# A change to a kernel

A Trainium2 kernel in Tile. Each change is traced through the code before it is run; then its result is given, and at the end why.

## The inputs

From the reference program:

~~~python
D_MODEL = 1024
BATCH = 1
SEQ = 512
DEPTH = 1
HEAD_DIM = 64
NA_HEADS = 8
NA_WIDTH = NA_HEADS * HEAD_DIM
NA_ROWS = 8
NA_COLS = 16
GRID_W = 64
DIL_PAIRS = ((128, 1), (512, 4), (2048, 16))
NB_GROUPS = len(DIL_PAIRS)
NB_HEADS_PER_GROUP = 4
NB_HEADS = NB_GROUPS * NB_HEADS_PER_GROUP
NB_WIDTH = NB_HEADS * HEAD_DIM
ALIBI_MAX_EXP = 8.0
LOCAL_QBLOCK = 64
D_FF = 2816
N_IN = 3 * NA_WIDTH + 3 * NB_WIDTH + 2 * D_MODEL
NORM_EPS = 1e-6
ATTN_SCALE = HEAD_DIM ** -0.5
DEPTH_2 = 2
CHUNK = 64
Q_BLOCK = 128
N_MIXERS = 4
GW = D_MODEL // N_MIXERS
HG = GW // HEAD_DIM
CG = GW // HG
DQ = HEAD_DIM // 2
RW_DECAY_RANK = 32
RW_A_RANK = 32
RW_GATE_RANK = 64
RW_GN_EPS = 64e-5
SG_CHUNK = 128
FFN_CONV = 3
ROPE_THETA = 10000.0
EPS = 1e-6
NEG_INF = -1e30
A_SIZES = [GW, GW, GW, RW_DECAY_RANK, RW_A_RANK, RW_GATE_RANK]
B_SIZES = [GW, GW, GW]
C_SIZES = [GW, GW]
D_SIZES = [GW, GW, GW, HG]
GROUP_COLS = [sum(A_SIZES), sum(B_SIZES), sum(C_SIZES), sum(D_SIZES)]
def setup_inputs(seed=0):
    out = dict(first_inputs(seed))
    for name, value in second_inputs(seed + 1).items():
        if name != "x":
            out[name + "_2"] = value
    return out
def setup_inputs(seed=0):
    import zlib
    import numpy as np
    out = dict(_drawn_inputs(seed))
    spreads = {}
    factors = {'ffn2_post_g': 3.532,
     'ada_b_2': 2.67,
     'norm1_g_2': 4.674,
     'norm2_g_2': 4.237,
     'rw_w0_2': 4.168,
     'rw_w_up_2': 4.879,
     'rw_a0_2': 8.0,
     'rw_k_k_2': 200.0,
     'rw_k_a_2': 8.0,
     'rw_ln_g_2': 64.0,
     'rw_ln_b_2': 200.0,
     'df_lam_q1_2': 43.882,
     'df_lam_k1_2': 42.815,
     'df_lam_q2_2': 8.0,
     'df_lam_k2_2': 64.0,
     'df_q_g_2': 8.0,
     'df_k_g_2': 8.0,
     'df_sub_g_2': 200.0,
     'sg_b_2': 23.163,
     'sg_ln_g_2': 35.69,
     'sg_ln_b_2': 64.0,
     'fx_q_g_2': 67.842,
     'fx_k_g_2': 65.933,
     'fx_f_b_2': 34.454,
     'ffn_conv_b_2': 22.806}
    for name, (base, spread) in spreads.items():
        noise = np.random.default_rng([zlib.crc32(name.encode()), seed]).standard_normal(out[name].shape)
        drawn = base * np.exp(spread * noise) if base else spread * noise
        out[name] = jnp.asarray(drawn.astype(out[name].dtype))
    for name, factor in factors.items():
        out[name] = (out[name] * factor).astype(out[name].dtype)
    return out
~~~

## The kernel

This version passes the check below. Parts that the changes do not touch are left out, as marked.

~~~python
import math
from contextlib import ExitStack
import numpy as np
import concourse.bass as bass
import concourse.tile as tile
from concourse import mybir
F32 = mybir.dt.float32
F32R = mybir.dt.float32r
AF = mybir.ActivationFunctionType
ALU = mybir.AluOpType
AX = mybir.AxisListType
P = 128
T = 512
H = 256
DFF = 2816
NEG = -1.0e30
def chunks(n, per):
    k = -(-n // per)
    return [n // k + (j < n % k) for j in range(k)]
CW = 1568
class Prog:
    def __init__(s, nc, tc, ctx, i):
        s.nc, s.tc, s.i = nc, tc, i
        E = ctx.enter_context
        s.cp = E(tc.tile_pool(name="const", bufs=1))
        s.xp = E(tc.tile_pool(name="xp", bufs=1))
        s.ap = E(tc.tile_pool(name="act", bufs=36))
        s.op = E(tc.tile_pool(name="out", bufs=30))
        s.wp = E(tc.tile_pool(name="w", bufs=22))
        s.rp = E(tc.tile_pool(name="raw", bufs=4))
        s.ep = E(tc.tile_pool(name="e", bufs=4))
        s.tp = E(tc.tile_pool(name="tmp", bufs=5))
        s.mp = E(tc.tile_pool(name="mini", bufs=10))
        s.dp = E(tc.tile_pool(name="ada", bufs=2))
        s.pp = E(tc.tile_pool(name="ps", bufs=7, space=bass.MemoryType.PSUM))
        s.sp = E(tc.tile_pool(name="sps", bufs=4, space=bass.MemoryType.PSUM))
        s.qp = E(tc.tile_pool(name="qps", bufs=2, space=bass.MemoryType.PSUM))
        s.dtp = E(tc.tile_pool(name="diltab", bufs=2))
        s.rsp = E(tc.tile_pool(name="rsp", bufs=1))
        s.vp = E(tc.tile_pool(name="vec", bufs=1))
        s.zp = E(tc.tile_pool(name="scratch", bufs=1, space=bass.MemoryType.DRAM))
# ... lines 42 to 44 left out
        s.call, s.cn = s.cp.tile([P, CW], F32, name="consts"), 0
        s.off = {}
    def const(s, w):
        s.cn += w
        return s.call[:, s.cn - w:s.cn]
    def act(s, dt=F32):
        s.n += 1
        return s.ap.tile([P, T], dt, tag="a", name=f"a{s.n}")
    def oact(s, dt=F32):
        s.n += 1
        return s.op.tile([P, T], dt, tag="o", name=f"o{s.n}")
    def tmp(s):
        s.n += 1
        return s.tp.tile([P, T], F32, tag="t", name=f"t{s.n}")[:, :H]
    def tm(s):
        return s.e()[:, :H] if s.half else s.tmp()
    def raw(s):
        s.n += 1
        return s.rp.tile([P, T], F32, tag="raw", name=f"raw{s.n}")
    def e(s):
        s.n += 1
        return s.ep.tile([P, T], F32, tag="e", name=f"e{s.n}")
    def ne(s):
        s.n += 1
        return s.ep.tile([P, T], F32, tag="n", name=f"n{s.n}", bufs=4)
    def mini(s, w=1):
        s.n += 1
        return s.mp.tile([P, 16], F32, tag="m", name=f"m{s.n}")[:, :w]
    def one_col(s):
        s.n += 1
        return s.mp.tile([P, 1], F32, tag="c", name=f"c{s.n}", bufs=24)
    def ps(s):
        s.n += 1
        return s.pp.tile([P, T], F32, tag="g", name=f"g{s.n}")
    def rps(s):
        s.n += 1
        return s.qp.tile([P, T], F32, tag="r", name=f"r{s.n}")
    def sps(s):
        s.n += 1
        return s.sp.tile([P, T], F32, tag="s", name=f"s{s.n}")
    def split(s, hi, lo, src):
        s.nc.scalar.copy(out=hi, in_=src)
        s.nc.vector.tensor_tensor(out=lo, in0=src, in1=hi.bitcast(F32), op=ALU.subtract)
    def split_act(s, t, new):
        hi, lo = new(F32R), new(F32R)
        s.split(hi[:], lo[:], t[:])
        return hi, lo
    def load_w(s, name, ksizes, cols=P):
# ... lines 93 to 96 left out
        for kc in ksizes:
            for w in chunks(kc, T // cols):
# ... lines 99 to 102 left out
                hi = s.wp.tile([P, T], F32R, tag="w", name=f"hi{s.n}")
                lo = s.wp.tile([P, T], F32R, tag="w", name=f"lo{s.n}")
# ... lines 105 to 108 left out
        return out
    def mm3(s, o, ws, xs, c0=0, c1=T, first=True, last=True):
        mm = s.nc.tensor.matmul
        n = len(ws)
        for k in range(n):
            wh, wl = ws[k]
            xh, xl = xs[k]
            mm(o, wh, xh[:, c0:c1], start=(first and k == 0), stop=False)
            mm(o, wh, xl[:, c0:c1], start=False, stop=False)
            mm(o, wl, xh[:, c0:c1], start=False, stop=(last and k == n - 1))
    def vecs(s, name, eng=None):
        d = s.i[name]
        t = s.const(d.shape[1])
        s.later((eng or s.nc.sync).dma_start(out=t, in_=d))
        return t
    def after(s, later, earlier):
        s.tc.add_manual_dep(later.ins, earlier.ins.name, mybir.DependencyInfo(mybir.DependencyClass.NoSync, mybir.DependencyReason.DATA), reason="order")
    def pair(s, first, second):
        a = first()
        s.after(second(), a)
    def later(s, dma):
        if s.hold is not None:
            s.after(dma, s.hold)
    def ln_exp(s):
        s.tc.keep_in_program_order(s.nc.scalar.preload_act_table_set("natural_log_exp_and_others"))
# ... lines 134 to 141 left out
        nc.scalar.activation(l, v, AF.Ln, bias=s.eps)
        nc.scalar.activation(l, l, AF.Exp, scale=-0.5, bias=s.lnc)
# ... lines 144 to 146 left out
    def sq_add(s, acc, src, first, eng=None):
        nc = s.nc
        if first:
            nc.scalar.activation(acc, src, AF.Square)
        else:
            q = (s.e() if src.shape[1] > H else s.tm())[:, :src.shape[1]]
            nc.scalar.activation(q, src, AF.Square)
            (eng or nc.vector).tensor_tensor(out=acc, in0=acc, in1=q, op=ALU.add)
    def sq(s, src):
        q = (s.e() if src.shape[1] > H else s.tm())[:, :src.shape[1]]
        s.nc.scalar.activation(q, src, AF.Square)
        return q
    def rs_tile(s):
        s.n += 1
        return s.rsp.tile([P, T], F32, tag="rs", name=f"rs{s.n}")
    def split_hi(s, hl, src, g, c0, c1):
        s.nc.scalar.activation(hl[0][:, c0:c1], src, AF.Copy, scale=g)
    def split_lo(s, hl, src, g, c0, c1):
        s.nc.vector.scalar_tensor_tensor(out=hl[1][:, c0:c1], in0=src, scalar=g, in1=hl[0][:, c0:c1].bitcast(F32), op0=ALU.mult, op1=ALU.subtract)
    def scaled_split(s, hl, src, g, c0, c1):
        s.split_hi(hl, src, g, c0, c1)
        s.split_lo(hl, src, g, c0, c1)
    def new_h(s):
        return [(s.act(F32R), s.act(F32R)) for _ in range(8)]
    def out_gemm(s, name, ksizes, a, tail, nsplit, nxt, bg=None):
        nc = s.nc
        f, last = [], []
# ... lines 174 to 201 left out
    def preload(s, *names):
        s.ready += [s.load_w(n, [8]) for n in names]
    def first_ws(s, names):
        if not s.ready:
            s.preload(*names)
        r, s.ready = s.ready, []
        return r
    def first_group(s, ws, ps, h):
        mm = s.nc.tensor.matmul
        for c in (0, H):
            for k in range(8):
                hh, hl = h[k][0][:, c:c + H], h[k][1][:, c:c + H]
                for w, p in zip(ws, ps):
                    o = p[:, c:c + H]
                    mm(o, w[k][0], hh, start=(k == 0), stop=False)
                    mm(o, w[k][0], hl, start=False, stop=False)
                    mm(o, w[k][1], hh, start=False, stop=(k == 7))
# ... lines 219 to 221 left out
        def evac(j, pg, pu):
            t = s.e()[:, :T]
            nc.vector.tensor_tensor(out=t, in0=pg, in1=rs, op=ALU.mult)
            nc.scalar.activation(t, t, AF.Silu)
            nc.gpsimd.tensor_tensor(out=t, in0=t, in1=rs, op=ALU.mult)
            t2 = s.e()[:, :T]
            nc.vector.tensor_tensor(out=t2, in0=pu, in1=t, op=ALU.mult)
            al_ = s.oact if 8 <= j < 20 else s.act
            ah, al = al_(F32R), al_(F32R)
            s.split(ah[:], al[:], t2)
            a.append((ah, al))
# ... lines 233 to 273 left out
        mm = s.nc.tensor.matmul
        ps = [s.ps() for _ in views]
# ... lines 276 to 287 left out
    def mix1(s, h, rs, tail, nxt):
        nc = s.nc
        mm = nc.tensor.matmul
        nat = [lambda t, j=j: t[:, j * P:(j + 1) * P] for j in range(4)]
        mod4 = [lambda t, b=b: t[:, b::4] for b in range(4)]
        def to_act(lst):
            def f(m, p):
                t = s.act()
                nc.vector.tensor_tensor(out=t, in0=p, in1=rs, op=ALU.mult)
                lst.append(t)
            return f
        def to_tok(lst, j0):
            def f(m, p):
                nc.scalar.activation(lst[m], p, AF.Copy, scale=rst[:, j0 + m:j0 + m + 1])
            return f
        def rs_tok():
            p = s.sps()
            for j in range(8):
                mm(p[:, j:j + 1], (nat + mod4)[j](rs), s.ident[:, 0:1], start=True, stop=True)
            t = s.const(8)
            nc.vector.tensor_copy(out=t, in_=p[:, :8])
            return t
        q, k = [], []
        def q_blocks(m, p):
            t = s.act()
            tok = "p (r i c) -> p r i c"
            nc.vector.tensor_tensor(out=t.rearrange("p (i r c) -> p r i c", i=4, r=8), in0=p.rearrange(tok, i=4, r=8), in1=rs.rearrange(tok, i=4, r=8), op=ALU.mult)
            q.append(t)
# ... lines 316 to 344 left out
        banks = [(s.sps(), s.sps()), (s.sps(), s.sps()), (s.rps(), s.rps())]
        par = 0
        for hp in range(4):
# ... lines 348 to 362 left out
            for i in range(4):
                Ss = banks[par % 3]
                par += 1
                def scores(hh):
                    lo, up = 64 * hh, 64 * hh + 64
                    kv = k[hp][lo:up].rearrange("p (r c) -> p r c", c=64)[:, :, c0s[i]:c0s[i] + 32]
                    return mm(Ss[hh][:, :256], q[hp][lo:up, i * P:(i + 1) * P], kv, start=True, stop=True)
# ... lines 370 to 383 left out
                O = Ss[1]
                def values(hh, hf):
                    hd = 2 * hp + hh
                    return mm(O[64 * hh:64 * hh + 64, :P], win[i][hf][:, hd * 64:hd * 64 + 64], pt[:, hh * 256 + hf * P:hh * 256 + (hf + 1) * P], start=(hf == 0), stop=(hf == 1))
# ... lines 388 to 393 left out
        for jp in range(2):
# ... lines 395 to 397 left out
            for b in range(4):
                s.n += 1
                tab = s.dtp.tile([P, 1536], F32, tag="dt", name=f"dt{s.n}")
# ... lines 401 to 405 left out
                def scores(g, hh):
                    lo, up, Sa, Sb, _, _ = hs[hh]
                    return mm(Sa if g == 0 else Sb[:, (g - 1) * P:g * P], qk[2 * g][lo:up, b::4], qk[1][lo:up, :] if g == 0 else qk[2 * g + 1][lo:up, b::4], start=True, stop=True)
# ... lines 409 to 428 left out
                O = S1[1]
                def values(g, j, hh):
                    lo, up, _, _, e, e2 = hs[hh]
                    hd = (2 * jp + hh) * 64
                    if g == 0:
                        return mm(O[lo:up, :P], v0[j][:, hd:hd + 64], e[:, j * P:(j + 1) * P], start=(j == 0), stop=(j == 3))
                    hd += (g - 1) * 256
                    return mm(O[lo:up, g * P:(g + 1) * P], v12[b][:, hd:hd + 64], e2[:, (g - 1) * P:g * P], start=True, stop=True)
# ... lines 437 to 442 left out
        def gate(m, p):
            t = s.oact() if m < 10 else s.act()
            nc.vector.tensor_tensor(out=t, in0=p, in1=rs, op=ALU.mult)
            nc.scalar.activation(t, t, AF.Tanh, scale=0.5)
            gates.append(t)
# ... lines 448 to 470 left out
    def ada_steps(s, l):
# ... lines 472 to 475 left out
        for m in range(48):
            s.n += 1
            ch = s.dp.tile([P, 2 * T], F32, tag="ada", name=f"ada{s.n}")
# ... lines 479 to 489 left out
    def run_some(s, gen, n):
        if gen is None:
            return
        for _ in range(n):
            if next(gen, s) is s:
                return
    def merge(s, *gens):
        gens = list(gens)
        while gens:
            for g in list(gens):
                if next(g, s) is s:
                    gens.remove(g)
    def norm_h(s, x, h, r, G, sh, c0, c1):
        nc = s.nc
        ts = [None] * 8
        for k in range(9):
            if k < 8:
                ts[k] = s.tm()
                nc.vector.scalar_tensor_tensor(out=ts[k], in0=x[k][:, c0:c1], scalar=G[:, k:k + 1], in1=r, op0=ALU.mult, op1=ALU.mult)
                nc.scalar.activation(h[k][0][:, c0:c1], ts[k], AF.Identity, bias=sh[:, k:k + 1])
            if k:
                j = k - 1
                nc.vector.scalar_tensor_tensor(out=h[j][1][:, c0:c1], in0=ts[j], scalar=sh[:, j:j + 1], in1=h[j][0][:, c0:c1].bitcast(F32), op0=ALU.add, op1=ALU.subtract)
    def out_gemm2(s, name, ksizes, a, x, gv, tail, nsplit, nxt, bg=None, order=None):
        nc = s.nc
        last = []
        acc = s.ne()
        def evac(m, p, c0, c1):
            xm = x[m][:, c0:c1]
            nc.vector.scalar_tensor_tensor(out=xm, in0=p, scalar=gv[:, m:m + 1], in1=xm, op0=ALU.mult, op1=ALU.add)
            if tail is None:
                nc.sync.dma_start(out=s.out[m * P:(m + 1) * P, c0:c1], in_=xm)
            else:
                if m < 7:
                    s.sq_add(acc[:, c0:c1], xm, m == 0, nc.gpsimd if c1 - c0 == T else nc.vector)
                else:
                    accs.append(s.sq(xm))
# ... lines 527 to 577 left out
        ps = [s.ps() for _ in range(4)]
# ... lines 579 to 616 left out
        for _ in range(3):
# ... lines 618 to 624 left out
    def layer(s, l, x, h, tail, nxt, bg_ffn):
        nc = s.nc
        mm = nc.tensor.matmul
        V = s.load_vec(l)
# ... lines 629 to 631 left out
        def shift(m, p):
            t = s.oact()
            nc.scalar.activation(t, p, AF.Copy, scale=V["omu"][:, m:m + 1])
            nc.vector.scalar_tensor_tensor(out=t[:, 1:], in0=p[:, :T - 1], scalar=V["mu"][:, m:m + 1], in1=t[:, 1:], op0=ALU.mult, op1=ALU.add)
            lst, j = dest[m]
            lst[j] = t
            if m == 0:
                s.rw_gates(V, t)
            if m in (1, 2):
                s.rw_keys(V, t, m - 1)
# ... lines 642 to 646 left out
        def evu(m, p):
            nc.scalar.copy(out=uC[m], in_=p)
        def ev2(j, p):
            nc.scalar.copy(out=vC[j], in_=p)
# ... lines 651 to 663 left out
        def norm(m, p, gq, gk, ones, n):
            t = s.act()
            nc.scalar.activation(t, p, AF.Copy, scale=V[gq if m < 2 else gk])
            sq = s.ne()
            nc.scalar.activation(sq, p, AF.Square)
            v = p
            mm(v, s.c[ones], sq, start=True, stop=True)
            r = s.ne()
            s.rsqrt(v, n, r, sq)
            return t, r, sq
        def evD(m, p):
            t, r, _ = norm(m, p, "xqg", "xkg", "bo64", "D")
            for hh in range(2):
                x, lo, ot = s.act(), 64 * hh, 64 - 64 * hh
                (nc.gpsimd if hh else nc.vector).tensor_tensor(out=x[lo:lo + 64], in0=t[lo:lo + 64], in1=r[lo:lo + 64], op=ALU.mult)
                if m < 2:
                    one = ot + 32 * m
                    nc.gpsimd.memset(x[ot:ot + 64], 0.0)
                    nc.gpsimd.memset(x[one:one + 1], 1.0)
                qkD.append(x)
# ... lines 684 to 687 left out
        def ev1(j, p):
            nc.scalar.copy(out=vD[j], in_=p[:, :256])
            nc.vector.tensor_tensor(out=lf[:, 4 * j:4 * j + 4], in0=p[:, 256:260], in1=V["fb"], op=ALU.add)
# ... lines 691 to 694 left out
        cos, sin = s.rs_tile(), s.wp.tile([P, T], F32, tag="w", name=f"sin{s.n}")
# ... lines 696 to 698 left out
        def evB(m, p):
            t, r, t2 = norm(m, p, "qg", "kg", "bo32", "B")
            nc.gpsimd.tensor_tensor(out=t2, in0=t, in1=sin, op=ALU.mult)
            nc.vector.stream_shuffle(t2, t2, [16 + f for f in range(16)] + list(range(16)))
            nc.gpsimd.tensor_tensor(out=t, in0=t, in1=cos, op=ALU.mult)
            nc.gpsimd.tensor_tensor(out=t, in0=t, in1=t2, op=ALU.add)
            nc.vector.tensor_tensor(out=t, in0=t, in1=r, op=ALU.mult)
            (qB if m < 2 else kB).append(t)
# ... lines 707 to 711 left out
        vB = [vb2[j // 2][:, j % 2 * 256:j % 2 * 256 + 256] for j in range(4)]
        s.proj_b(f"wvB{l}", 256, h, nat, lambda j, p: nc.scalar.copy(out=vB[j], in_=p))
        for n, _ in enumerate(s.mix_b(l, V, qB, kB, vB, y)):
# ... lines 715 to 724 left out
        def t1(accs, c):
            if c == 0:
                s.h2 = s.new_h()
            r = s.tm()
            s.hold = s.rsq(accs, r)
            s.norm_h(x, s.h2, r, s.G[l, 1], s.mod[l][:, 24:32], c, c + H)
        s.out_gemm2(f"wo{l}", [8], y, x, s.mod[l][:, 16:24], t1, 4, [f"up{l}"] * 4, order=(0, 1, 4, 5, 2, 3, 6, 7))
        s.ffn2(s.h2, l, x, V, tail, nxt, bg_ffn)
    def load_vec(s, l):
        nc = s.nc
        t = s.vp.tile([P, T], F32, tag="vec", name=f"vec{l}")[:, :sum(w for _, w in VEC2) - 17]
        s.later(nc.sync.dma_start(out=t, in_=s.i["vec2"][l, :, 17:]))
        d = s.vp.tile([P, 64], F32, tag="der", name=f"der{l}")
# ... lines 738 to 755 left out
        es = d[:, 15:17]
# ... lines 757 to 763 left out
        V["wc"] = s.vp.tile([P, 16], F32, tag="wc", name=f"wc{l}")
# ... lines 765 to 767 left out
        mm = nc.tensor.matmul
# ... lines 769 to 774 left out
        for ft in range(2):
# ... lines 776 to 785 left out
    def rw_keys(s, V, k, ft):
        sq = s.oact()
        s.nc.scalar.activation(sq, k, AF.Square, scale=V["kk"][:, ft:ft + 1])
        s.ksq[ft] = sq
    def rw_prep(s, V, x, k, r, v):
        nc = s.nc
        mm = nc.tensor.matmul
# ... lines 793 to 796 left out
        for ft in range(2):
# ... lines 798 to 804 left out
            for ch in range(8):
                cc = slice(ch * 64, ch * 64 + 64)
                nc.vector.tensor_tensor_scan(out=c[:, cc], data0=s.onew, data1=ld[:, cc], initial=0.0, op0=ALU.add, op1=ALU.add)
            em = ld
            act(em, c, AF.Exp, scale=-C2)
            act(c, c, AF.Exp, scale=C2)
            wc = V["wc"][:, 8 * ft:8 * ft + 8]
            nc.gpsimd.tensor_copy(out=wc, in_=c[:, 63::64])
            k2 = s.oact()
            s.last_act = act(k2, al, AF.Identity, scale=V["kah"][:, fc], bias=V["kac"][:, fc])
            tt(out=k2, in0=k2, in1=k[ft], op=ALU.mult)
            kn = rs
            stt(out=kn, in0=k[ft], scalar=V["kk"][:, fc], in1=rs, op0=ALU.mult, op1=ALU.mult)
            stt(out=al, in0=al, scalar=1.0, in1=kn, op0=ALU.add, op1=ALU.mult)
            KR, BK = [], []
            for hf in range(2):
                cc = slice(hf * H, hf * H + H)
                kr = s.oact()
                krv = kr.rearrange("p (c j t) -> p c j t", c=4, j=2)
# ... lines 824 to 830 left out
                    def half(t):
                        return t[:, cc].rearrange("p (u q t) -> p u q t", u=2, q=2)[:, :, q]
# ... lines 833 to 840 left out
            pb = s.rps()
            mm(pb, s.c["bo64"], rk, start=True, stop=True)
            bo = s.oact()
            tt(out=bo, in0=pb, in1=v[ft], op=ALU.mult)
            R["bonus"].append(bo)
    def rw_mix(s, V, y):
        nc = s.nc
        mm, tr = nc.tensor.matmul, nc.tensor.transpose
        tt, act = nc.vector.tensor_tensor, nc.scalar.activation
        R = s.rw
        bank = s.rps
        g8 = "p (g c) -> p g c"
        def chunk(lst, ft, ch):
            return lst[ft][ch // 4][:, ch % 4 * P:ch % 4 * P + P]
        N = [s.oact() for _ in range(2)]
        for hh in range(2):
            lo = 64 * hh
            p = bank()
            for u in range(4):
                for ft in range(2):
                    for q in range(2):
                        kr, bk = chunk(R["KR"], ft, 2 * u + q), chunk(R["BK"], ft, 2 * u + q)
                        c = u * P + ft * 64
                        mm(p[64 * q:64 * q + 64, c:c + 64], kr[lo:lo + 64, :64], bk[lo:lo + 64, 64 - 64 * q:128 - 64 * q], start=True, stop=True)
            for w in range(2):
                tt(out=N[w].rearrange(g8, g=8)[:, hh::2], in0=p[:, w * H:w * H + H].rearrange(g8, g=4), in1=s.c["nmask"].unsqueeze(1).broadcast_to([P, 4, 64]), op=ALU.mult)
        A, B = s.oact(), s.oact()
        Nc, pr, Nb, X = A[:, :H], A[:, H:].rearrange("p (i j) -> p i j", i=16), B[:, :H], B[:, H:]
        for w in range(2):
            t = s.oact()
            nc.gpsimd.tensor_tensor(out=t.rearrange(g8, g=8), in0=N[w].rearrange(g8, g=8), in1=s.c["m16"].unsqueeze(1).broadcast_to([P, 8, 64]), op=ALU.mult)
            nc.vector.tensor_reduce(out=Nc[:, P * w:P * w + P].rearrange("p (g j) -> p g j", g=8), in_=t.rearrange("p (g b j) -> p g j b", g=8, b=4), axis=AX.X, op=ALU.add)
        dn = s.zp.tile([16, P, 16], F32, tag="dn", name=f"dn{s.n}")
# ... lines 874 to 878 left out
        for i in range(1, 16):
            tt(out=pr[:, :i, :i], in0=X3[:, :i, :i], in1=N3[:, i, :i].unsqueeze(2).broadcast_to([P, i, i]), op=ALU.mult)
            nc.vector.tensor_reduce(out=X3[:, i, :i], in_=pr[:, :i, :i].rearrange("p j c -> p c j"), axis=AX.X, op=ALU.add, negate=True)
        XT = s.oact()
        nc.vector.tensor_copy(out=XT[:, :H].rearrange("p (j i) -> p i j", j=16), in_=X3)
        dx = s.zp.tile([2, 16, P, 16], F32, tag="dx", name=f"dx{s.n}")
# ... lines 885 to 907 left out
        Xn, Xt = [], []
        m16 = s.c["m16"].rearrange("p (b j) -> p b j", b=4).unsqueeze(1).broadcast_to([P, 8, 4, 16])
        for j, (lst, eng) in enumerate(((Xn, nc.gpsimd), (Xt, nc.vector))):
            for w in range(2):
                t = s.oact()
                eng.tensor_tensor(out=t.rearrange("p (g b j) -> p g b j", g=8, b=4), in0=cx[:, j * H + P * w:j * H + P * w + P].rearrange("p (g j) -> p g j", g=8).unsqueeze(2).broadcast_to([P, 8, 4, 16]), in1=m16, op=ALU.mult)
                lst.append(t)
        def blocks(p, a, b):
            for g in range(8):
                for q in range(2):
                    r, c = slice(64 * q, 64 * q + 64), slice(g * 64, g * 64 + 64)
                    mm(p[r, c], a[r, c], b[r, c], start=True, stop=True)
        for lev in range(2):
            ts = []
            for w in range(2):
                p = bank()
                blocks(p, N[w], Xt[w])
                t = s.oact()
                tt(out=t.rearrange(g8, g=8), in0=p.rearrange(g8, g=8), in1=s.c[f"lev{lev}"].unsqueeze(1).broadcast_to([P, 8, 64]), op=ALU.mult)
                ts.append(t)
            ps = []
# ... lines 929 to 938 left out
        AT = []
        def make_at(u):
            AT.append([])
            for hh in range(2):
                lo = 64 * hh
                p = bank()
                for q in range(2):
                    for ft in range(2):
                        kr, bk = chunk(R["KR"], ft, 2 * u + q), chunk(R["BK"], ft, 2 * u + q)
                        c = q * 256 + ft * P
                        mm(p[:, c:c + P], bk[lo:lo + 64], kr[lo:lo + 64], start=True, stop=True)
                a = s.oact()
                tt(out=a.rearrange("p (h c) -> p h c", h=4), in0=p.rearrange("p (h c) -> p h c", h=4), in1=s.c["atmask"].unsqueeze(1).broadcast_to([P, 4, P]), op=ALU.mult)
                AT[u].append(a)
        make_at(0)
# ... lines 954 to 956 left out
        S = None
        Sb = []
        St = s.vp.tile([P, T], F32, tag="St", name=f"St_{s.n}")
# ... lines 960 to 962 left out
        for ch in range(8):
            u, q = ch // 2, ch % 2
            bt = BKt[u][:, q * 256:q * 256 + 256]
            at = [AT[u][hd % 2][:, q * 256 + hd // 2 * P:q * 256 + hd // 2 * P + P] for hd in range(4)]
            vr = slice(64 * q, 64 * q + 64)
            br = slice(64 - 64 * q, 128 - 64 * q)
            w2 = s.oact()
            sv, U = w2[:, :H], w2[:, H:]
# ... lines 971 to 973 left out
            for hd in range(4):
                mm(p[vr, hd * 64:hd * 64 + 64], at[hd][:, :64], sv[:, hd * 64:hd * 64 + 64], start=(hd == 0), stop=(S is None and hd == 3))
            if S is not None:
                for ft in range(2):
                    mm(p[vr, ft * P:ft * P + P], chunk(R["KR"], ft, ch)[:, :64], S[:, ft * P:ft * P + P], start=False, stop=(ft == 1))
            nc.scalar.copy(out=U[vr], in_=p[vr, :256])
            for hd in range(4):
                gc = (u % 2 * 4 + hd) * 64
                mm(p[br, hd * 64:hd * 64 + 64], Xt[u // 2][vr, gc:gc + 64], U[vr, hd * 64:hd * 64 + 64], start=True, stop=True)
            act(sv[br], p[br, :256], AF.Copy, scale=-0.5)
            if ch < 7:
                S2 = Sb[ch % 2]
                if S is not None:
                    for ft in range(2):
                        c = slice(ft * P, ft * P + P)
                        nc.gpsimd.tensor_scalar(out=Sw[:, c], in0=S[:, c], scalar1=V["wc"][:, 8 * ft + ch:8 * ft + ch + 1], scalar2=1.0, op0=ALU.mult, op1=ALU.mult)
                for ft in range(2):
                    c = ft * P
                    mm(p[:, 256 + c:256 + c + P], bt[:, c:c + P], sv[:, c:c + P], start=True, stop=True)
                for ft in range(2):
                    for lo in (0, 64):
                        r, c = slice(lo, lo + 64), slice(ft * P + lo, ft * P + lo + 64)
                        pc = p[r, 256 + ft * P + lo:256 + ft * P + lo + 64]
                        wc = V["wc"][r, 8 * ft + ch:8 * ft + ch + 1]
                        if S is None:
                            nc.vector.tensor_scalar(out=S2[r, c], in0=pc, scalar1=wc, scalar2=None, op0=ALU.mult)
                        else:
                            nc.vector.scalar_tensor_tensor(out=S2[r, c], in0=pc, scalar=wc, in1=Sw[r, c], op0=ALU.mult, op1=ALU.add)
            py = bank()
            for hd in range(4):
                lo, c = hd % 2 * 64, hd // 2 * 64
                mm(py[lo:lo + 64, c:c + 64], sv[:, hd * 64:hd * 64 + 64], at[hd][:, 64:], start=(hd < 2), stop=(S is None and hd >= 2))
            if S is not None:
                for ft in range(2):
                    mm(py[:, ft * 64:ft * 64 + 64], S[:, ft * P:ft * P + P], chunk(R["KR"], ft, ch)[:, 64:], start=False, stop=(ft == 1))
            for j in range(2):
                nc.scalar.copy(out=yT[j][:, ch * 64:ch * 64 + 64], in_=py[:, 64 * j:64 * j + 64])
            S = S2
# ... lines 1012 to 1017 left out
        for _ in s.rw_post(V, y, H, T):
            pass
    def rw_post(s, V, y, c0, c1):
        nc = s.nc
        mm = nc.tensor.matmul
        tt = nc.vector.tensor_tensor
        R = s.rw
        cc = slice(c0, c1)
        for ft in range(2):
            fc = slice(ft, ft + 1)
            yt = R["y"][ft][:, cc]
            p = s.rps()[:, :c1 - c0]
            mm(p, s.c["bo64"], yt, start=True, stop=True)
            nc.vector.scalar_tensor_tensor(out=yt, in0=p, scalar=-1.0 / 64, in1=yt, op0=ALU.mult, op1=ALU.add)
            yield
# ... lines 1033 to 1035 left out
            p = s.rps()[:, :c1 - c0]
            mm(p, s.c["bo64"], sq, start=True, stop=True)
            s.rsqrt(p, "A", r, sq)
            yield
            tt(out=yt, in0=yt, in1=r, op=ALU.mult)
            nc.scalar.activation(yt, yt, AF.Identity, scale=V["lng"][:, fc], bias=V["lnb"][:, fc])
            nc.gpsimd.tensor_tensor(out=yt, in0=yt, in1=R["bonus"][ft][:, cc], op=ALU.add)
            p = s.rps()[:, :c1 - c0]
            mm(p, V["lr"][64:, ft * P:ft * P + P], R["x"][64:, cc], start=True, stop=True)
            tt(out=yt, in0=p, in1=yt, op=ALU.mult)
            y[ft] = R["y"][ft]
            yield
    def forget(s, lf, kx):
        nc = s.nc
        mm = nc.tensor.matmul
        ts, tt = nc.vector.tensor_scalar, nc.vector.tensor_tensor
        t, n = s.mini(16), s.mini(16)
        nc.vector.scalar_tensor_tensor(out=t, in0=lf, scalar=-1.0, in1=lf, op0=ALU.mult, op1=ALU.max)
        nc.scalar.activation(t, t, AF.Exp, scale=-1.0)
        nc.scalar.activation(t, t, AF.Ln, bias=1.0)
        nc.vector.scalar_tensor_tensor(out=n, in0=lf, scalar=0.0, in1=t, op0=ALU.min, op1=ALU.subtract)
        p = s.sps()
        mm(p[:, :16], s.c["tri"], n, start=True, stop=True)
        mm(p[:, 16:32], s.ones, n, start=True, stop=True)
        F = s.mini(16)
        o = s.mini(16)
        ts(out=o[:, :12], in0=p[:, 16:28], scalar1=-1024.0, scalar2=None, op0=ALU.mult)
        ts(out=F, in0=p[:, :16], scalar1=-1.0, scalar2=None, op0=ALU.mult)
        for j in range(1, 4):
            if j > 1:
                tt(out=o[:, 4 * j - 4:4 * j], in0=o[:, 4 * j - 4:4 * j], in1=o[:, 4 * j - 8:4 * j - 4], op=ALU.add)
            tt(out=F[:, 4 * j:4 * j + 4], in0=F[:, 4 * j:4 * j + 4], in1=o[:, 4 * j - 4:4 * j], op=ALU.add)
        fx = s.ne()
        nc.gpsimd.memset(fx, 0.0)
        fv, f3 = fx.rearrange("p (j r) -> p j r", j=4), F.rearrange("p (j h) -> p j h", j=4)
        for hh in range(2):
            nc.gpsimd.tensor_copy(out=fv[:, :, 64 - 64 * hh:128 - 64 * hh:32], in_=f3[:, :, hh::2])
        p = s.sps()
        for j in range(4):
            nc.tensor.transpose(p[:, j * P:j * P + P], fx[:, j * P:j * P + P], s.ident)
        for ft in range(2):
            for hh in range(2):
                ot = 64 - 64 * hh
                nc.scalar.copy(out=kx[2 * ft + hh][ot:ot + 64], in_=p[ot:ot + 64])
    def att_tail(s, S, e, pt, W, v, hd, o, ri):
        nc = s.nc
        for c in range(W // P):
            nc.tensor.transpose(S[:, c * P:c * P + P], e[:, c * P:c * P + P], s.ident)
        s.par = (s.par + 1) % 6
        if s.par:
            nc.scalar.copy(out=pt[:, :W], in_=S[:, :W])
        else:
            nc.vector.tensor_copy(out=pt[:, :W], in_=S[:, :W])
        for c in range(W // P):
            nc.tensor.matmul(S[:, :64], pt[:, c * P:c * P + P], v[c][:, hd * 64:hd * 64 + 64], start=(c == 0), stop=(c == W // P - 1))
        return nc.scalar.activation(o, S[:, :64], AF.Copy, scale=ri)
    def masked(s, e, S, mask, m):
        W = S.shape[1]
        s.nc.vector.tensor_tensor_reduce(out=e, in0=S, in1=mask[:, T - W:], op0=ALU.add, op1=ALU.min, scale=-1.0, scalar=1e30, accum_out=m)
    def apart(s, q, i, n, t):
        mk = s.mk[:, n - 2:2 * n - 2].unsqueeze(2).broadcast_to([P, n, P])
        s.nc.gpsimd.tensor_tensor(out=t.rearrange("p (n c) -> p n c", n=n), in0=q[:, i * P:i * P + P].unsqueeze(1).broadcast_to([P, n, P]), in1=mk, op=ALU.mult)
    def mix_d(s, V, q, k, vD, y):
        nc = s.nc
        mm = nc.tensor.matmul
        ys = q[0], q[2]
        y[6], y[7] = ys
        for i in ID:
            W = P * (i + 1)
            for ft in range(2):
                st = s.mini(6)
                Ss, es = [], []
                for hh in range(2):
                    S, e = s.sps(), s.e()
                    mm(S[:, :W], q[2 * ft + hh][:, i * P:i * P + P], k[2 * ft + hh][:, :W], start=True, stop=True)
                    m = st[:, hh:hh + 1]
                    s.masked(e[:, :W], S[:, :W], s.dmask, m)
                    nc.scalar.activation(e[:, :W], e[:, :W], AF.Exp, scale=-1.0, bias=m, accum_out=st[:, 2 + hh:3 + hh])
                    Ss.append(S)
                    es.append(e)
                nc.vector.reciprocal(st[:, 4:6], st[:, 2:4])
                for hh in range(2):
                    S, e = Ss[hh], es[hh]
                    nc.gpsimd.tensor_scalar(out=e[:, :W], in0=e[:, :W], scalar1=st[:, 4 + hh:5 + hh], scalar2=1.0, op0=ALU.mult, op1=ALU.mult)
                    for c in range(i + 1):
                        nc.tensor.transpose(S[:, c * P:c * P + P], e[:, c * P:c * P + P], s.ident)
                    nc.scalar.copy(out=e[:, :W], in_=S[:, :W])
                O = Ss[1]
                def values(hh, c):
                    hd = (2 * ft + hh) * 64
                    return mm(O[64 * hh:64 * hh + 64, :P], vD[c][:, hd:hd + 64], es[hh][:, c * P:c * P + P], start=(c == 0), stop=(c == i))
                for c in range(i + 1):
                    s.pair(lambda: values(1, c), lambda: values(0, c))
                nc.scalar.copy(out=ys[ft][:, i * P:i * P + P], in_=O[:, :P])
                yield
    def mix_b(s, l, V, q, k, vB, y):
        nc = s.nc
        mm = nc.tensor.matmul
        ts = nc.vector.tensor_scalar
        for ft in range(2):
            o = s.act()
            for i in IB:
                W = P * (i + 1)
                st = s.mini(16)
                es, Ss = [], []
                qx = s.act()
                s.apart(q[ft], i, 4, qx)
                for hh in range(2):
                    S = s.ps()
                    Ss.append(S)
                    for mp in range(2):
                        if mp:
                            S = S[:, W:] if 2 * W <= T else s.ps()
                        e, x = s.act(), 2 * hh + mp
                        mm(S[:, :W], qx[:, x * P:x * P + P], k[ft][:, :W], start=True, stop=True)
                        j = 2 * mp + hh
                        m = st[:, j:j + 1]
                        s.masked(e[:, :W], S[:, :W], s.bmask, m)
                        nc.scalar.activation(e[:, :W], e[:, :W], AF.Exp, scale=-1.0, bias=m, accum_out=st[:, 4 + j:5 + j])
                        es.append(e)
                c = st[:, 12:14]
                nc.vector.reciprocal(st[:, 8:12], st[:, 4:8])
                nc.vector.tensor_tensor(out=c, in0=st[:, 10:12], in1=st[:, 4:6], op=ALU.mult)
                ts(out=c, in0=c, scalar1=V["nlam"], scalar2=1.0e35, op0=ALU.mult, op1=ALU.min)
                ts(out=c, in0=c, scalar1=-1.0e35, scalar2=None, op0=ALU.max)
                for hh in range(2):
                    e, e2 = es[2 * hh], es[2 * hh + 1]
                    nc.vector.scalar_tensor_tensor(out=e[:, :W], in0=e2[:, :W], scalar=c[:, hh:hh + 1], in1=e[:, :W], op0=ALU.mult, op1=ALU.add)
                    x = s.att_tail(Ss[hh], e, e2, W, vB, 2 * ft + hh, o[:, i * P + hh * 64:i * P + hh * 64 + 64], st[:, 8 + hh:9 + hh])
                    if ft == 1 and i == IB[LATE]:
                        s.late_b = x
                    yield
            sq = s.act()
            ts(out=o, in0=o, scalar1=1.0e30, scalar2=-1.0e30, op0=ALU.min, op1=ALU.max)
            nc.scalar.activation(sq, o, AF.Square, scale=2.0 ** -40)
            ss = s.mini(8)
            nc.vector.tensor_reduce(out=ss, in_=sq.rearrange("p (h d) -> p h d", h=8), axis=AX.X, op=ALU.add)
            ts(out=ss, in0=ss, scalar1=1.0 / 64, scalar2=1e-6 * 2.0 ** -80, op0=ALU.mult, op1=ALU.add)
            r = s.tiny_rsqrt(ss, 8, 3.4028234e38 * 2.0 ** -86)
            ts(out=r, in0=r, scalar1=2.0 ** -40, scalar2=None, op0=ALU.mult)
            o3 = o.rearrange("p (h d) -> p h d", h=8)
            nc.vector.tensor_tensor(out=o3, in0=o3, in1=r.unsqueeze(2).broadcast_to([P, 8, 64]), op=ALU.mult)
            p = s.sps()
            for i in range(4):
                nc.tensor.transpose(p[:, i * P:i * P + P], o[:, i * P:i * P + P], s.ident)
            y[2 + ft] = s.act()
            nc.scalar.activation(y[2 + ft], p, AF.Copy, scale=V["subg"])
            yield
    def mix_c(s, l, V, u, v, y):
        nc = s.nc
        mm = nc.tensor.matmul
        wt = s.e()
        nc.sync.dma_start(out=wt, in_=s.i["sg_w"][l])
        tab = s.tmp()
        nc.sync.dma_start(out=tab, in_=s.i["sg_b"][l])
        nc.gpsimd.tensor_tensor(out=wt.rearrange("p (g i) -> p g i", g=4), in0=wt.rearrange("p (g i) -> p g i", g=4), in1=s.c["tri"].unsqueeze(1).broadcast_to([P, 4, P]), op=ALU.mult)
        st, mv = s.mini(6), None
        mvs, vv = s.mini(8), s.mini(4)
        for j in range(4):
            st = s.mini(6)
            nc.vector.bn_stats(out=st, in_=v[j])
            nc.vector.bn_aggr(out=mvs[:, 2 * j:2 * j + 2], in_=st)
        nc.vector.tensor_scalar(out=vv, in0=mvs[:, 1::2], scalar1=1e-6, scalar2=None, op0=ALU.add)
        r = s.tiny_rsqrt(vv, 4)
        for j in range(4):
            nc.vector.tensor_scalar(out=v[j], in0=v[j], scalar1=mvs[:, 2 * j:2 * j + 1], scalar2=r[:, j:j + 1], op0=ALU.subtract, op1=ALU.mult)
        p = s.sps()
        mm(p, s.ones, wt, start=True, stop=True)
        for g in range(4):
            rows, c = slice(g % 2 * 64, g % 2 * 64 + 64), slice(g // 2 * P, g // 2 * P + P)
            t = s.mini()
            nc.vector.tensor_scalar(out=t[rows], in0=V["sglnb"][rows, g // 2:g // 2 + 1], scalar1=1024.0, scalar2=None, op0=ALU.mult)
            nc.vector.scalar_tensor_tensor(out=tab[rows, c], in0=p[rows, g * P:g * P + P], scalar=t[rows], in1=tab[rows, c], op0=ALU.mult, op1=ALU.add)
        for ft in range(2):
            p = s.sps()
            for g in (2 * ft, 2 * ft + 1):
                rows = slice(g % 2 * 64, g % 2 * 64 + 64)
                for j in range(4):
                    mm(p[rows, j * P:j * P + P], v[j][:, g * 64:g * 64 + 64], wt[:, g * P:g * P + P], start=True, stop=True)
            t = s.e()
            t3 = "p (j i) -> p j i"
            nc.vector.scalar_tensor_tensor(out=t.rearrange(t3, j=4), in0=p.rearrange(t3, j=4), scalar=V["sglng"][:, ft:ft + 1], in1=tab[:, ft * P:ft * P + P].unsqueeze(1).broadcast_to([P, 4, P]), op0=ALU.mult, op1=ALU.add)
            nc.gpsimd.tensor_tensor(out=u[ft], in0=t, in1=u[ft], op=ALU.mult)
            y[4 + ft] = u[ft]
RSQ = {"D": (64, 1e-6), "B": (32, 1e-6), "A": (64, 64e-5)}
PESQ = (0,)
DN = (0, 2, 1, 2)
LATE = 1
IB = (0, 2, 1, 3)
ID = (1, 0, 3, 2)
VEC2 = [("mu", 7), ("w0", 2), ("a0", 2), ("kk", 2), ("ka", 2), ("rk", 2), ("lng", 2), ("lnb", 2), ("qg", 1), ("kg", 1), ("xqg", 1), ("xkg", 1), ("sglng", 2), ("sglnb", 2), ("fb", 4), ("subg", 1), ("conv", 132), ("convb", 44), ("lr", 256)]
C2 = ["bo64", "bo32", "atmask", "lev0", "lev1", "tri", "m16", "nmask"]
C2R = ["dmask", "bmask"]
V1 = ["ffn1_pre_g", "ffn1_post_g", "mix_pre_g", "mix_post_g", "ffn2_pre_g", "ffn2_post_g"]
def program(nc, tc, i, out):
    with ExitStack() as ctx:
# ... lines 1232 to 1242 left out
        s.eps, s.one, s.lnc = s.k["eps"], s.k["one"], s.k["lnc"]
        s.ones = s.const(P)
        nc.vector.memset(s.ones, 1.0 / 1024)
        x = [s.xp.tile([P, T], F32, name=f"x{k}") for k in range(8)]
# ... lines 1247 to 1258 left out
        st = {}
        def consts():
            s.va = s.vecs("va")
            s.cs = s.dp.tile([P, 2 * T], F32, tag="c", name="silu_c", bufs=1)
# ... lines 1263 to 1266 left out
            for n in C2:
                w = 64 if n in ("nmask", "lev0", "lev1", "m16") else P
                s.c[n] = mats[:, o:o + w]
                o += w
            s.mk = mats[:, o:o + 6]
            cm = s.cp.tile([P, 2 * T], mybir.dt.bfloat16, name="masks")
            for j in range(2):
                t = s.e()
                s.later(nc.sync.dma_start(out=t, in_=i["matsr"][:, j * T:j * T + T]))
                nc.scalar.copy(out=cm[:, j * T:j * T + T], in_=t)
            s.dmask, s.bmask = cm[:, :T], cm[:, T:]
        s.par = 0
        s.onew = s.const(64)
# ... lines 1280 to 1282 left out
        def tail(post_g, pre_g):
            def fn(f, accs, c, e):
                r = s.tm()
                s.rsq(accs, r)
                if c == 0:
                    st["h"] = s.new_h()
                    if pre_g is not None:
                        st["rs"] = s.rs_tile()
                xs = [t[:, c:e] for t in x]
                us = [None] * 8
                def upd(k):
                    us[k] = s.tm()
                    eng = nc.gpsimd if k % 2 else nc.vector
                    eng.tensor_tensor(out=us[k], in0=f[k][:, c:e], in1=r, op=ALU.mult)
                upd(0)
                upd(1)
                for k in range(8):
                    if k + 2 < 8:
                        upd(k + 2)
                    nc.vector.scalar_tensor_tensor(out=xs[k], in0=us[k], scalar=g[post_g][:, k:k + 1], in1=xs[k], op0=ALU.mult, op1=ALU.add)
                    if pre_g is not None:
                        s.split_hi(st["h"][k], xs[k], g[pre_g][:, k:k + 1], c, e)
                        if k:
                            s.split_lo(st["h"][k - 1], xs[k - 1], g[pre_g][:, k - 1:k], c, e)
                if pre_g is not None:
                    s.split_lo(st["h"][7], xs[7], g[pre_g][:, 7:8], c, e)
                if pre_g is None and c in PESQ:
                    a2 = [lambda k=k: s.sq(xs[k]) for k in range(8)]
                else:
                    a2 = s.ne() if c else s.e()
                    a2 = [a2[:, :H], a2[:, H:]] if c else [a2[:, :H]]
                    for k in range(7):
                        b = k % len(a2)
                        s.sq_add(a2[b], xs[k], k < len(a2), nc.gpsimd if b or not c else nc.vector)
                    a2.append(s.sq(xs[7]))
                if pre_g is None:
                    r = s.tm()
                    s.rsq(a2, r)
# ... lines 1321 to 1331 left out
        def start(j):
            if j == 0:
                return w0
            if j == 2:
                return consts()
            acc = s.ne()
            for k in range(8):
                s.sq_add(acc, x[k], k == 0, nc.gpsimd)
            for c in (0, H):
                s.hold = s.rsq([acc[:, c:c + H]], rs[:, c:c + H])
            return [s.load_w(n, [8]) for n in ("f1_g", "f1_u")]
# ... lines 1343 to 1345 left out
        def t2(accs, c):
            if c == 0:
                st["h"] = s.new_h()
            r = s.tm()
            s.hold = s.rsq(accs, r)
            s.norm_h(x, st["h"], r, s.G[1, 0], s.mod[1][:, 0:8], c, c + H)
        s.layer(0, x, st["h"], t2, ["wA1"] * 4, s.ada_steps(1))
        s.layer(1, x, st["h"], None, [], None)
def pack_a(w, ks):
    kd, m = w.shape
    w4 = w.reshape(kd // P, P, m // P, P)
    parts = []
    for j in range(m // P):
        k = 0
        for kc in [c for kc in ks for c in chunks(kc, 4)]:
            parts.append(w4[k:k + kc, :, j].transpose(1, 0, 2).reshape(-1))
            k += kc
    return np.concatenate(parts)
def pack_b(w):
    kd, n = w.shape
    per = T // n
    return np.ascontiguousarray(w.reshape(kd // P // per, per, P, n).transpose(0, 2, 1, 3)).reshape(-1)
def col(v):
    return np.asarray(v).reshape(-1, P).T
def na_tables(rpb):
# ... lines 1371 to 1373 left out
    cc = np.clip(np.arange(48)[None, None, :] - 16 - c[:, None, None], -15, 15) + 15
    bias = rpb[:, rr, cc].reshape(8, P, 384)
    masks = np.zeros((3, P, 8, 32), np.float32)
    for j, (i, c0) in enumerate(((0, 0), (1, 8), (3, 32))):
# ... lines 1378 to 1381 left out
        masks[j] = np.where(ok, 0, NEG)[:, None, :]
    return np.ascontiguousarray(bias), masks.reshape(3, P, 256)
def dil_tables():
    slopes = np.exp2(-8.0 * (np.arange(12, dtype=np.float32) + 1.0) / 12).astype(np.float32)
# ... lines 1386 to 1396 left out
def consts2():
# ... lines 1398 to 1408 left out
    c["dmask"] = np.where(Cc <= R, 0.0, NEG)
    c["bmask"] = np.where(Cc // 64 <= R // 64, 0.0, NEG)
    c["m16"] = r64 // 16 == c64 // 16
    c["nmask"] = 0.5 * (np.arange(64)[None, :] < (i % 64)[:, None])
    mk = np.concatenate([R // 64 == j for j in range(2)] + [R // 32 == j for j in range(4)], axis=1)
    mats = np.concatenate([np.asarray(c[n], np.float32) for n in C2] + [mk.astype(np.float32)], axis=1)
    matsr = np.concatenate([np.concatenate([np.zeros((P, T - P)), c[n]], axis=1) for n in C2R], axis=1).astype(np.float32)
    inv = (1.0 / (np.float32(10000.0) ** (np.arange(0, 32, 2, dtype=np.float32) / np.float32(32)))).astype(np.float32)
# ... lines 1417 to 1419 left out
def rep(v):
    return np.broadcast_to(np.asarray(v).reshape(1, -1), (P, np.asarray(v).size))
def prepare2(a, f):
    f["c"] = rep(a["c_2"][0])
# ... lines 1424 to 1427 left out
    for l in range(2):
        va += [col(a["norm1_g_2"][l]), col(a["norm2_g_2"][l]), col(a["ada_b_2"][l])]
        v = {
            "mu": col(a["rw_mu_2"][l][perm]), "w0": col(a["rw_w0_2"][l]), "a0": col(a["rw_a0_2"][l]), "kk": col(a["rw_k_k_2"][l]),
            "ka": col(a["rw_k_a_2"][l]), "rk": col(a["rw_r_k_2"][l].reshape(-1)), "lng": col(a["rw_ln_g_2"][l]), "lnb": col(a["rw_ln_b_2"][l]),
            "qg": col(np.tile(a["df_q_g_2"][l], 4)), "kg": col(np.tile(a["df_k_g_2"][l], 4)),
            "xqg": col(np.tile(a["fx_q_g_2"][l], 2)), "xkg": col(np.tile(a["fx_k_g_2"][l], 2)),
            "sglng": col(a["sg_ln_g_2"][l]), "sglnb": col(a["sg_ln_b_2"][l]), "fb": rep(a["fx_f_b_2"][l]), "subg": col(np.tile(a["df_sub_g_2"][l], 2)),
# ... lines 1436 to 1439 left out
        vec2.append(np.concatenate([v[n] for n, _ in VEC2], axis=1))
# ... lines 1441 to 1444 left out
        B, C, D = w[:, 896:1664], w[:, 1664:2176], w[:, 2176:2948]
# ... lines 1446 to 1480 left out
def kernel(**inputs):
# ... lines 1482 to 1486 left out
    for n, t in f.items():
        arrays[f"in_{n}"] = t
        aps[n] = nc.dram_tensor(f"in_{n}", t.shape, mybir.dt.from_np(t.dtype), kind="ExternalInput").ap()
    out = nc.dram_tensor("out", (1024, T), F32, kind="ExternalOutput").ap()
# ... lines 1491 to 1495 left out
~~~

## The check

Each version is built for the chip and then run in the instruction-level simulator with its race detector on. The run must end, and the outputs must be finite and agree with the reference within bounds. A version can fail by a data race, a semaphore race, a deadlock, NaN or inf, wrong values, a read of memory that it has not written, or a refusal by the build. The simulator fills memory that was never written with NaN and refuses most reads of bytes that still belong to an earlier tile. Tile gives a tile its slot at its first write; tiles of one tag take their slots in the order in which the code first writes them, while other ready work may be reordered; a deadlock over slots is found when the kernel is built.

## Change 1, to the kernel above

~~~diff
--- before.py
+++ after.py
@@ -1137,22 +1137,22 @@
             for i in IB:
                 W = P * (i + 1)
                 st = s.mini(16)
-                es, Ss = [], []
-                qx = s.act()
-                s.apart(q[ft], i, 4, qx)
-                for hh in range(2):
-                    S = s.ps()
-                    Ss.append(S)
-                    for mp in range(2):
-                        if mp:
-                            S = S[:, W:] if 2 * W <= T else s.ps()
-                        e, x = s.act(), 2 * hh + mp
-                        mm(S[:, :W], qx[:, x * P:x * P + P], k[ft][:, :W], start=True, stop=True)
-                        j = 2 * mp + hh
-                        m = st[:, j:j + 1]
-                        s.masked(e[:, :W], S[:, :W], s.bmask, m)
-                        nc.scalar.activation(e[:, :W], e[:, :W], AF.Exp, scale=-1.0, bias=m, accum_out=st[:, 4 + j:5 + j])
-                        es.append(e)
+                two = 2 * W <= T
+                banks = [s.ps() for _ in range(2 if two else 4)]
+                Ss = [banks[x // 2][:, x % 2 * W:] if two else banks[x] for x in range(4)]
+                es = [s.act() for _ in range(4)]
+                last = None
+                for x in (0, 2, 1, 3):
+                    r = slice(32 * x, 32 * x + 32)
+                    ins = mm(Ss[x][:, :W], q[ft][r, i * P:i * P + P], k[ft][r, :W], start=True, stop=True)
+                    if last is not None:
+                        s.after(ins, last)
+                    last = ins
+                for x in (0, 2, 1, 3):
+                    j = 2 * (x % 2) + x // 2
+                    e, m = es[x], st[:, j:j + 1]
+                    s.masked(e[:, :W], Ss[x][:, :W], s.bmask, m)
+                    nc.scalar.activation(e[:, :W], e[:, :W], AF.Exp, scale=-1.0, bias=m, accum_out=st[:, 4 + j:5 + j])
                 c = st[:, 12:14]
                 nc.vector.reciprocal(st[:, 8:12], st[:, 4:8])
                 nc.vector.tensor_tensor(out=c, in0=st[:, 10:12], in1=st[:, 4:6], op=ALU.mult)
@@ -1161,7 +1161,7 @@
                 for hh in range(2):
                     e, e2 = es[2 * hh], es[2 * hh + 1]
                     nc.vector.scalar_tensor_tensor(out=e[:, :W], in0=e2[:, :W], scalar=c[:, hh:hh + 1], in1=e[:, :W], op0=ALU.mult, op1=ALU.add)
-                    x = s.att_tail(Ss[hh], e, e2, W, vB, 2 * ft + hh, o[:, i * P + hh * 64:i * P + hh * 64 + 64], st[:, 8 + hh:9 + hh])
+                    x = s.att_tail(Ss[2 * hh], e, e2, W, vB, 2 * ft + hh, o[:, i * P + hh * 64:i * P + hh * 64 + 64], st[:, 8 + hh:9 + hh])
                     if ft == 1 and i == IB[LATE]:
                         s.late_b = x
                     yield
~~~

### Trace

1. The diff, hunk by hunk.
- Hunk 1, `mix_b`: removes `qx` and `s.apart`; the score matmuls now contract over 32 partitions, `q[ft][r, ...]` against `k[ft][r, :W]`, `r = slice(32 * x, 32 * x + 32)`. PSUM tiles of tag `g` are taken up front (2 or 4); all four matmuls come first in the order 0, 2, 1, 3, chained by `s.after`; `masked` and Exp follow, into four `act` tiles (tag `a`) and columns of `st`.
- Hunk 2: `att_tail` receives `Ss[2 * hh]` for `Ss[hh]`.

2. Values. Does the slice equal the old masking? `mk` holds two columns `R // 64 == j`, then four columns `R // 32 == j`. With `n = 4`, `s.mk[:, n - 2:2 * n - 2]` is columns 2:6, the 32-row masks. Block `x` of `qx` was therefore `q` zeroed outside partitions 32x..32x+31, contracted over 128 rows. The new matmul sums the same 32 products. The arithmetic is unchanged.

3. Indices. Old: `x = 2 * hh + mp`, `j = 2 * mp + hh`, `es` appended in order of `x`. New: `j = 2 * (x % 2) + x // 2` gives x=0→0, x=2→1, x=1→2, x=3→3, equal to the old values. `st[:, 0:4]` is written by `masked`, `st[:, 4:8]` by the Exp accumulators, all before `reciprocal(st[:, 8:12], st[:, 4:8])`. `es[2 * hh]` and `es[2 * hh + 1]` keep their meaning, and each is written on `[:, :W]` before any read.

4. Operand legality. `q[ft][r]` and `k[ft][r]` both start at partition 0, 64, 32, 96 in issue order; outputs start at PSUM partition 0 with 128 partitions. The Trainium skill, "TensorE: Matmul & The Clock Gate", states that the row of the tile position follows the start partition of both operands, at 0/32/64/96, and that K=32 slices in distinct row groups run concurrently, starting a few nanoseconds apart. All four starts are on that list, so the operands are legal, and the four matmuls are four different row tiles.

5. PSUM layout, `IB = (0, 2, 1, 3)`, `T = 512`; a `ps` tile is 512 fp32 = 2 KiB per partition, one bank.
- i=0: W=128, `two` true. `Ss[0] = banks[0][:, 0:]`, `Ss[1] = banks[0][:, 128:]`, `Ss[2] = banks[1][:, 0:]`, `Ss[3] = banks[1][:, 128:]`.
- i=2: W=384, `two` false, four banks, one each.
- i=1: W=256, `2 * W = 512 <= T`, `two` true; x=1 and x=3 write columns 256:512.
- i=3: W=512, four banks.
All writes stay in bounds. `Ss[2 * hh]` is the offset-0 view of bank `hh` when `two` holds and `banks[2 * hh]` otherwise, the same role as the old `Ss[hh]`.

6. First trip on TensorE, ft=0, i=0:
- x=0: rows 0-31 → `banks[0]` columns 0:128.
- x=2: rows 64-95 → `banks[1]` columns 0:128.
- x=1: rows 32-63 → `banks[0]` columns 128:256.
- x=3: rows 96-127 → `banks[1]` columns 128:256.
x=0 and x=1 are different row tiles writing one bank on all four quadrants; so are x=2 and x=3. The Trainium skill, "PSUM — Partial Sum Buffer", states that different row tiles must not access one bank at the same time, that software has to synchronise them, and that two such writes into one bank and quadrant raise the collision error. Disjoint columns do not help, since the unit is bank and quadrant. What separates x=0 from x=1?

7. Candidate: `s.after(ins, last)`. The helper adds `DependencyClass.NoSync`, an ordering edge without a semaphore wait. It fixes the issue order 0, 2, 1, 3. Matmuls start and end in program order, but that lets x=1 start while x=0 still streams. The edge does not close the suspicion.

8. Candidate: the matmul in between. x=2 sits on rows 64-95, a third row group, so it overlaps x=0 instead of holding the array until x=0 ends. Each streams 128 columns, far longer than the start offset of step 4. x=1 shares rows with neither x=0 nor x=2, so nothing in the array holds it back. The interleaved order leaves the overlap in place.

9. Candidate: waits from Tile. x=0 and x=1 write disjoint columns, so there is no data dependency between them. Tile serialises same-bank accesses of two different engines within a tile; two TensorE instructions get queue order only, and writes from different row tiles are the stated exception that needs a PSUM tile per row tile. In the old code `masked` of `mp=0` read the bank between the two matmuls, and both matmuls used all 128 rows. The new code moves every `masked` behind all four matmuls, so that VectorE read no longer stands between them. The inputs are the same `q[ft]` and `k[ft]` tiles for all four, so x=1 has no later producer to wait for. Finding: two unsynchronised row-tile writes into one bank, on trips i=0 and i=1, for both `ft`.

10. Accumulation bits. Every score matmul has `start=True, stop=True`; x=1 clears the bits of `banks[0]`, not the data of x=0, and nothing accumulates onto it. In `att_tail` the group into `S[:, :64]` opens with `start=(c == 0)`. No fault here.

11. Trips i=2 and i=3. Four live tiles, four banks, one row tile each: no collision. The transposes in `att_tail` write `Ss[2 * hh]` after reading `e`, which depends on `masked` of both x = 2hh and 2hh+1, so a semaphore orders them behind those matmuls.

12. Slots. Tag `g` has `bufs=7`. Four are now first written together; `banks[1]` and `banks[3]` are released after `masked`, which needs `es` slots of tag `a` (`bufs=36`). Tag `a` holds four `es` per trip as before and one tile fewer, `qx`. The old code also held up to four `g` tiles per trip, though the `mp=1` ones one after another. The caller's loop around `mix_b` is partly left out, so other live `g` tiles cannot be counted; the printed lines show no cycle.

13. Removed block. The GpSimd write of `qx` and the wait on it go. The matmuls now read `q[ft]` directly, written last by VectorE in `evB`; Tile tracks that read-after-write under the same tile name. `q[ft]` is not overwritten in `mix_b`. This is safe.

14. Weighing. Values, indices, operand starts and first writes hold. The one fault is that of steps 6 to 9: it sits on the first trip, i=0, and is in the code on every schedule, since only a NoSync edge and an unrelated row tile lie between two row-tile writes to one bank. A slot deadlock is only possible and unsupported by the printed lines. Whether the builder refuses the pattern before the run, the Trainium skill does not say. The forecast is a PSUM bank conflict reported as a data race.

Verdict before the run: it fails with a data race (chance of passing: 17 in 100).

### Result

The version failed with a data race.

~~~text
PsumBankConflict: PSUM bank conflict (core 0): PE WRITE(g2071_12873) and the earlier PE WRITE(g2071_12873) both use PSUM bank 0, partitions 0-31, and nothing orders them: the earlier instruction is PE instruction #6895 and engine PE is only synchronized with PE instructions through #6885. PSUM collision: two Tensor Engine matmuls from different row tiles (stationary operands at SBUF partitions 0 and 32, tiling mode 32x128) write the same PSUM bank quadrant (partitions 0-127 and 0-127) without ordering. The PE array runs different row tiles of one tiling mode concurrently; on trn2 this is NRT error 1004 (PSUM_COLLISION) at 4 or more fp32 columns per matmul and silently wrong sums at 1-2 columns.
Prior Instruction I-12879 :  PE Matmult wait:S[DVE_49]>=1372 out=[dt.float32@g2071_12873_set:[[512, 128], [1, 128]]] in=[dt.float32@a2034_12618_set:[[512, 32], [1, 128]], dt.float32@a2003_12441_set:[[512, 32], [1, 128]]] start_tensor_calc=True stop_tensor_calc=True tile_size=(32, 128) tile_position=(0, 0) 
Current Instruction I-12881 :  PE Matmult out=[dt.float32@g2071_12873_set+128:[[512, 128], [1, 128]]] in=[dt.float32@a2034_12618_set+16384:[[512, 32], [1, 128]], dt.float32@a2003_12441_set+16384:[[512, 32], [1, 128]]] start_tensor_calc=True stop_tensor_calc=True tile_size=(32, 128) tile_position=(32, 0)  update:S[PE_49]+=3
~~~

## Trying a fix

Steps 6 to 9 found this. I-12879 is x=0 at tile_position (0, 0), I-12881 is x=1 at (32, 0) and offset +128; both write g2071_12873. The `two` branch packs them together, so each row tile needs its own PSUM tile.

~~~diff
--- before.py
+++ after.py
@@ -1138,7 +1138,5 @@
                 W = P * (i + 1)
                 st = s.mini(16)
-                two = 2 * W <= T
-                banks = [s.ps() for _ in range(2 if two else 4)]
-                Ss = [banks[x // 2][:, x % 2 * W:] if two else banks[x] for x in range(4)]
+                Ss = [s.ps() for _ in range(4)]
                 es = [s.act() for _ in range(4)]
                 last = None
~~~

Every trip now gives its four row tiles four live banks, as i=2 and i=3 already did, so no bank receives two of them. `Ss[2 * hh]` still starts at column 0. Trips i=0 and i=1 take four `g` tiles instead of two. The odd tiles are released after `masked`, so the count held across a yield does not grow. Left-out callers keep a small risk of a slot deadlock or a hidden second fault. Chance of passing: 86 in 100.

The patched version passed the check.

The run confirms that a bank for each row tile removes the conflict, and that four `g` tiles per trip build without a slot deadlock; the patched version was not run on a chip. The patch cures the fault by giving each row tile its own bank, not by writing a wait between the matmuls. It gives up only the packing of two score tiles into one bank on trips i=0 and i=1; the 32-partition slices and the issue order stay. The printed lines show no second place to mend.

## Why change 1 failed

The rule comes from the Trainium skill, "PSUM — Partial Sum Buffer": different row tiles of one tiling mode must not write one bank and quadrant unsynchronised, even in disjoint columns. The original kernel shared the bank too (`S[:, W:] if 2 * W <= T`), but `s.apart` made both matmuls contract over all 128 partitions, so no two row tiles were involved. A chip would be harmed by the unpatched version too: at 128 fp32 columns overlapping writes raise error 1004 (not run on a chip).

The trace in hindsight. Steps 6 to 9 decided the case and hold. The result settles the open doubts of steps 12 and 14: the build accepted the pattern and all four row starts, and found no slot deadlock, so the failure came in the run. The collisions in `banks[1]` and on trip i=1 follow from the same lines but appear in no message (not run); the patched version has neither.

To carry over. When a matmul's contraction is cut into slices of the partitions, as here from 128 to 32, list the PSUM tile that each slice writes: slices starting at different partitions are different row tiles, and two of them writing one bank and quadrant with no wait between them can collide even in disjoint columns. A `NoSync` ordering edge or another row tile's matmul in between does not separate them.
